# A change to a kernel

A Trainium2 kernel in raw Bass. Each change is traced through the code before it is run; then its result is given, and at the end why.

## The inputs

From the reference program:

~~~python
D_MODEL = 1024
BATCH = 1
SEQ = 512
DEPTH = 1
D_MIX = D_MODEL
D_HG = D_MIX // 2
HG_HEAD_DIM = 128
HG_HEADS = D_HG // HG_HEAD_DIM
D_RG = D_MIX - D_HG
RG_BLOCKS = 8
RG_BLOCK_DIM = D_RG // RG_BLOCKS
RG_CONV_W = 4
RG_CONV_LEFT = RG_CONV_W // 2
RG_C = 8.0
D_FF = 2816
CHUNK = 64
EPS = 1e-6
N_MOD = 9
IN_COLS = 5 * D_HG + 2 * D_RG
kernel_name = "hymba_hgrn2_rglru_macaron_adaln"
~~~

The reference program's inputs, by name, type and shape:

~~~text
x: float32 [1, 512, 1024]
c: float32 [1, 1024]
w_ada: float32 [1, 1024, 9216]
b_ada: float32 [1, 9216]
ffn1_norm: float32 [1, 1024]
ffn1_w1: float32 [1, 1024, 2816]
ffn1_w3: float32 [1, 1024, 2816]
ffn1_w2: float32 [1, 2816, 1024]
mix_norm: float32 [1, 1024]
w_in: float32 [1, 1024, 3584]
hg_lb_fwd: float32 [2, 512]
hg_lb_bwd: float32 [2, 512]
hg_out_norm: float32 [1, 128]
rg_conv_w: float32 [1, 4, 512]
rg_conv_b: float32 [1, 512]
rg_wa_fwd: float32 [1, 8, 64, 64]
rg_ba_fwd: float32 [1, 512]
rg_wx_fwd: float32 [1, 8, 64, 64]
rg_bx_fwd: float32 [1, 512]
rg_lam_fwd: float32 [1, 512]
rg_wa_bwd: float32 [1, 8, 64, 64]
rg_ba_bwd: float32 [1, 512]
rg_wx_bwd: float32 [1, 8, 64, 64]
rg_bx_bwd: float32 [1, 512]
rg_lam_bwd: float32 [1, 512]
w_out: float32 [1, 1024, 1024]
ffn2_norm: float32 [1, 1024]
ffn2_w1: float32 [1, 1024, 2816]
ffn2_w3: float32 [1, 1024, 2816]
ffn2_w2: float32 [1, 2816, 1024]
final_norm: float32 [1024]
~~~

## The kernel

This version passes the check below. Parts that the changes do not touch are left out, as marked.

~~~python
from contextlib import ExitStack
import numpy as np
import concourse.bass as bass
from concourse import mybir
F32 = mybir.dt.float32
F32R = mybir.dt.float32r
U8 = mybir.dt.uint8
ALU = mybir.AluOpType
# ... lines 9 to 14 stand in the diff
KF = FF // P
TC = T // P
HEADS = 4
RT = 4
# ... lines 19 to 21 left out
HALF_UNITS = KF // 2
PAIR_UNITS = HALF_UNITS - 4
LEVELS = (64, 32, 16, 8, 4, 2, 1)
U_FFN1 = 0
U_MIX = U_FFN1 + 3 * KF
N_Z = 28
U_OUT = U_MIX + N_Z
U_FFN2 = U_OUT + 8
# ... lines 30 to 36 left out
OUT_BLOCKS = ([(k, o) for k in range(6) for o in range(4)] + [(k, o) for k in range(5) for o in (4, 5)]
              + [(k, o) for k in (6, 7) for o in range(4)] + [(k, o) for k in (5, 6, 7) for o in (4, 5)]
              + [(k, o) for o in (6, 7) for k in range(KD)])
Z_COLUMN = {"q": 0, "f": 512, "b": 1024, "v": 1536, "g": 2048, "rx": 2560, "gate": 3072}
BLOCKS = 4
COLUMNS = 32
# ... lines 43 to 51 left out
def build(nc, xt, wu, wada, c_rows, vecs_in, bd_in, consts_in, out):
    with ExitStack() as ctx:
        place = [nc.sbuf_base + (-nc.sbuf_base) % 64]
        def at(name, shape, dt, offset):
            n = int(np.prod(shape[1:])) * (1 if dt == U8 else 4)
            return nc.alloc_sbuf_tensor_at(name, shape, dt, offset=offset), offset + (n + 63) // 64 * 64
# ... lines 58 to 60 left out
        def sem(name):
            return ctx.enter_context(nc.semaphore(name))
        x = sb("x", [P, KD, T])
        h_at = place[0]
        hhi = sb("hhi", [P, KD, T], F32R)
        hlo = sb("hlo", [P, KD, T], F32R)
# ... lines 67 to 70 left out
        ident = sb("ident", [P, P])
        ones = sb("ones", [P, P])
        epst = sb("epst", [P, 1])
        cs32 = sb("cs32", [P, KD, COLUMNS])
        mods = sb("mods", [P, N_MOD * KD])
        scale = sb("scale", [P, 3 * KD])
        gates = sb("gates", [P, 3 * KD])
        rms = sb("rms", [P, TC])
        rinv = sb("rinv", [P, TC])
        tmp = sb("tmp", [P, 2, T])
# ... lines 81 to 84 left out
        half_b, half_gain = small[:, 56:72], small[:, 72:73]
        arena = place[0]
# ... lines 87 to 94 left out
        sq, off = at("sq", [P, 4, T], F32, off)
        silu_sb, off = at("silu_sb", [P, T], F32, off)
        g32, off = at("g32", [P, T], F32, off)
        sq0, _ = at("sq0", [P, KD, T], F32, off)
        ada, off = at("ada", [P, 4, D], F32, off)
        rows, _ = at("rows", [P, 2, T], F32, off)
# ... lines 101 to 107 stand in the diff
        vn, off = at("vn", [P, TC, T], F32, off)
        pt, off = at("pt", [P, TC * TC, P], F32, off)
# ... lines 110 to 123 left out
        xc, off = at("xc", [P, RT, T], F32, off)
        rxp, off = at("rxp", [P, RT, T + 4], F32, off)
        hr, _ = at("hr", [P, RT, T], F32, off - RT * (T + 4) * 4)
        gg, _ = at("gg", [P, RT, T], F32, off)
        ra, off = at("ra", [P, RT, T], F32, off)
        on, _ = at("on", [P, HEADS, T], F32, off)
        rt, off = at("rt", [P, RT, T], F32, off)
        ri, off = at("ri", [P, RT, T], F32, off)
        mask_f = dif[:].rearrange("p a l t -> p (a l t)")[:, 0:7 * P]
        a2 = tmp
        bd, off = at("bd", [P, 4, RT, P], F32, off)
        psum = ctx.enter_context(nc.psum_tensor("psum", [P, 8, T], F32))
        bank = [psum[:, b, :] for b in range(8)]
        def modq(q):
            return bank[6][:, 4 + 4 * q:8 + 4 * q]
# ... lines 139 to 147 stand in the diff
        rows_done, rows_copied, rows_added = sem("rows_done"), sem("rows_copied"), sem("rows_added")
        block_summed, block_ready, cs32_zero = sem("block_summed"), sem("block_ready"), sem("cs32_zero")
        extra_loaded = [sem(f"extra_loaded{i}") for i in range(2)]
        ada_loaded = [sem(f"ada_loaded{i}") for i in range(4)]
        raw_loaded = [sem(f"raw_loaded{i}") for i in range(2)]
        hi_done, lo_done, unit_used = sem("hi_done"), sem("lo_done"), sem("unit_used")
        ones_set, cs_done, small_done = sem("ones_set"), sem("cs_done"), sem("small_done")
        ada_added, mod_ready = sem("ada_added"), sem("mod_ready")
        cols_ready = sem("cols_ready")
        c_loaded, csr_done = sem("c_loaded"), sem("csr_done")
        sq_done, sq_added, sq_used = sem("sq_done"), sem("sq_added"), sem("sq_used")
        rms_done, rinv_done = sem("rms_done"), sem("rinv_done")
        rb_done, htmp_done = sem("rb_done"), sem("htmp_done")
# ... lines 161 to 166 stand in the diff
        conv_step, xc_ready = sem("conv_step"), sem("xc_ready")
        gates_summed, gate_evac, tanh_done, a_done = sem("gates_summed"), sem("gate_evac"), sem("tanh_done"), sem("a_done")
        a2_done, one_a2, root_done = sem("a2_done"), sem("one_a2"), sem("root_done")
# ... lines 170 to 177 left out
        on_step, on_done, yrg_done, yhi_done, y_ready = (sem("on_step"), sem("on_done"), sem("yrg_done"),
                                                         sem("yhi_done"), sem("y_ready"))
        def vec(name, i=0, n=1):
            return vecs[:, VEC[name] + i:VEC[name] + i + n]
        def mod(name, i=0, n=1):
            m = MODS.index(name) * KD + i
            return mods[:, m:m + n]
        SHIFT = ("sh1", "sh2", "sh3")
        STEPS = 4 + len(LEVELS)
        STEPS_AT = ([[0], [1, 2]] + [[g + 1] for g in range(2, 10)],
                    [[0, 1], [2], [3, 4], [5, 6], [7], [8, 9], [10]])
# ... lines 189 to 196 stand in the diff
            else:
# ... lines 198 to 205 left out
        def _(sp_):
# ... lines 207 to 221 left out
            with sp_.Fori(2, N_UNITS // 2) as j:
                for s in range(2):
# ... lines 224 to 247 stand in the diff
            for k in range(8):
# ... lines 249 to 255 left out
                                   ).then_inc(ada_loaded[k % 4], 16)
# ... lines 257 to 263 stand in the diff
            def square_a(dr, ct):
                gi = RT * dr + ct
                pool.wait_ge(a_done, gi + 1)
# ... lines 267 to 277 left out
        def _(act):
            def hi(j, slot):
                act.wait_ge(raw_loaded[slot], 16 if isinstance(j, int) and j == 0 else 16 * j)
                if not (isinstance(j, int) and j == 0):
                    act.wait_ge(unit_used, 2 * j + (slot - 1))
                nc.scalar.activation(whi[:, slot, :], raw[:, slot, :], ACT.Copy).then_inc(hi_done, 1)
            def hi_u(u):
# ... lines 285 to 296 stand in the diff
            def hi_extra(slot):
                act.wait_ge(extra_loaded[slot], 16)
                nc.scalar.activation(whi2[:, slot, :], raw2[:, slot, :], ACT.Copy).then_inc(hi_done, 1)
            def first_h(d):
                act.wait_ge(block_ready, 2 * (d // 2) + 1)
                act.wait_ge(htmp_done, d + 1)
                nc.scalar.activation(hhi[:, d, :], tmp[:, d % 2, :], ACT.Identity, bias=mod("sh1", d)).then_inc(hhi_done, 1)
            def rows_copy(q):
                act.wait_ge(rows_done, 2 * q + 1)
# ... lines 306 to 316 stand in the diff
                nc.scalar.activation(whi[:, slot, :], raw[:, slot, :], ACT.Copy).then_inc(hi_done, 1)
            def up_step(n, f, fp, i):
                j = (U_FFN1, U_FFN2)[n] // 2 + 2 * i + fp
# ... lines 320 to 345 left out
            def ffn_down(n):
# ... lines 347 to 353 left out
                for half in range(2):
                    u = u0 + HALF_UNITS * half
                    hi_u(u + 2)
                    if half:
                        for d in range(4):
                            square(norm, d)
                    with act.Fori(0, (PAIR_UNITS if half else HALF_UNITS - 1) // 2) as i:
# ... lines 361 to 372 stand in the diff
            nc.scalar.preload_act_table(ACT.Sqrt)
            for d in range(KD):
# ... lines 375 to 381 stand in the diff
            first_h(1)
# ... lines 383 to 391 left out
            for d in range(6, 8):
# ... lines 393 to 399 stand in the diff
                return bank[m % 2]
            def z_post(m):
                what, i = Z_UNITS[m]
                hi_u(U_MIX + m + 2)
                if what == "v":
# ... lines 405 to 411 stand in the diff
                    nc.scalar.activation(rxp[:, i, 2:2 + T], src, ACT.Copy).then_inc(z_evac, 1)
                elif what == "g":
                    nc.scalar.activation(sg[:, i, :], src, ACT.Tanh, scale=0.5).then_inc(z_evac, 1)
                elif what == "gate":
                    act.wait_ge(rg_scanned, RT + i + 1)
                    nc.scalar.activation(gg[:, i, :], src, ACT.Copy).then_inc(z_evac, 1)
                else:
                    if what == "q" and i >= 2:
                        act.wait_ge(qk_done, 10 * (i - 1))
                        act.wait_ge(scored, STEPS * (i - 1))
                    slot = {"f": 0, "q": 1, "b": 2}[what]
                    nc.scalar.activation(w3[:, i % 2, slot, :], src, ACT.Tanh, scale=0.5).then_inc(z_evac, 1)
            def logs(h):
# ... lines 425 to 431 left out
                for lane in range(2):
# ... lines 433 to 435 left out
                    nc.scalar.activation(k, k, ACT.Identity, bias=omk[:, c:c + 1],
                                         scale=nomh[:, c:c + 1]).then_inc(k_done, 1)
            def gate_post(dr, ct):
                gi = RT * dr + ct
# ... lines 440 to 448 stand in the diff
                                     scale=sp4[:, gi:gi + 1]).then_inc(tanh_done, 1)
            def rg_exp(dr, ct):
                gi = RT * dr + ct
# ... lines 452 to 519 left out
            def y_upper(k):
                if k < RT:
                    act.wait_ge(yrg_done, k + 1)
                else:
                    act.wait_ge(on_done, k - 3)
# ... lines 525 to 531 stand in the diff
            for ct in range(1, RT):
                z_post(4 + ct)
# ... lines 534 to 607 left out
            y_upper(6)
# ... lines 609 to 621 stand in the diff
        def _(dve):
            def lo(j, slot):
                dve.wait_ge(hi_done, 2 * j + (slot + 1))
                nc.vector.tensor_tensor(wlo[:, slot, :], raw[:, slot, :], whi[:, slot, :],
                                        ALU.subtract).then_inc(lo_done, 1)
            def lo_u(u):
                if u < N_UNITS:
                    lo(u // 2, u % 2)
# ... lines 630 to 673 left out
            def lower_extra(slot):
                dve.wait_ge(hi_done, 3 + slot)
                nc.vector.tensor_tensor(wlo2[:, slot, :], raw2[:, slot, :], whi2[:, slot, :], ALU.subtract
                                        ).then_inc(lo_done, 1)
# ... lines 678 to 696 stand in the diff
                after_first = not (isinstance(f, int) and KF * n + f == 0)
# ... lines 698 to 714 left out
            def update(n, d, src):
                if n == 1:
                    dve.wait_ge(unit_used, U_OUT + max(OUT_BLOCKS.index((KD - 1, d)) // 8 + 1, 5 + (d > 1)))
                else:
                    dve.wait_ge(unit_used, (U_FFN1, U_FFN2)[n // 2] + 2 * KF + HALF_UNITS
# ... lines 720 to 725 stand in the diff
                nc.vector.tensor_scalar(gates[:, KD * n:KD * n + KD], mod(g, 0, KD), (0.5, 1.0, 0.5)[n], None,
                                        ALU.mult).then_inc(cols_ready, 1)
# ... lines 728 to 730 left out
            def ffn_down(n):
# ... lines 732 to 734 left out
                for half in range(2):
# ... lines 736 to 739 left out
                    if half:
                        for d in range(4):
                            update(branch, d, bank[4 + d])
                    with dve.Fori(0, (PAIR_UNITS if half else HALF_UNITS - 1) // 2) as i:
# ... lines 744 to 755 stand in the diff
            dve.wait_ge(vecs_loaded, 32)
# ... lines 757 to 823 left out
            with dve.Fori(8, KF // 2) as i:
# ... lines 825 to 831 stand in the diff
            conv = [0]
# ... lines 833 to 868 left out
            def z_post(m):
                what, i = Z_UNITS[m]
                lo_u(U_MIX + m + 2)
                if what in "qg":
                    dst = w3[:, i % 2, 1, :] if what == "q" else sg[:, i, :]
                    dve.wait_ge(z_evac, EVACS[m])
                    nc.vector.scalar_tensor_tensor(dst, dst, 1.0, bank[m % 2], ALU.add, ALU.mult).then_inc(zq_done, 1)
                if what in "fb":
                    t = w3[:, i % 2, 2 * "fb".index(what), :]
                    dve.wait_ge(z_evac, EVACS[m])
                    nc.vector.tensor_scalar(t, t, TANH_MIN, None, ALU.max).then_inc(clamped, 1)
# ... lines 880 to 963 left out
            def y_lower(k):
# ... lines 965 to 971 stand in the diff
                convolve(m - 2)
# ... lines 973 to 1072 left out
            o_norm(3)
            lo_u(U_OUT + 5)
# ... lines 1075 to 1097 stand in the diff
                a, b = up[:, slot, col:col + P], low[:, slot, col:col + P]
                nc.tensor.matmul(dst, a, rhi, start=start, stop=False)
                nc.tensor.matmul(dst, a, rlo, start=False, stop=False)
                return nc.tensor.matmul(dst, b, rhi, start=False, stop=stop)
# ... lines 1102 to 1118 stand in the diff
                    if not (isinstance(f, int) and f < 2) or n:
                        pe.wait_ge((silu_done, gate_prod)[s], f + (KF * n - 1))
# ... lines 1121 to 1123 left out
            def down_unit(half, slot, rhs, first, last, wait_for):
                wait_for()
                for t in range(2):
# ... lines 1127 to 1133 stand in the diff
            def ffn_down(n):
                u0 = (U_FFN1, U_FFN2)[n] + 2 * KF
                for half in range(2):
                    u = u0 + HALF_UNITS * half
                    def wait_for(u=u, half=half):
                        pe.wait_ge(lo_done, u + 1)
                        if half == 0:
                            pe.wait_ge(glo_done, KF * n + 2)
                            pe.wait_ge(mod_ready, N_MOD - 2)
# ... lines 1143 to 1149 stand in the diff
                                pe.wait_ge(lo_done, 2 * i + (v + 1))
                                if half == 0:
                                    pe.wait_ge(glo_done, 4 * i + (KF * n + 4 + 2 * s))
                            down_unit(half, v % 2, rhs_of(4 * i + (2 + 2 * s)), False, False, wait_in)
                    if half == 0:
                        for s in range(2):
                            v = u + HALF_UNITS - 2 + s
                            def wait_last(v=v, s=s):
# ... lines 1158 to 1194 stand in the diff
                                           start=True, stop=True)
                return ins
            def norm_rb(n):
                pe.wait_ge(rinv_done, n + 1)
                spread_roots(rb(n)).then_inc(rb_done, 1)
# ... lines 1200 to 1268 left out
            with pe.Fori(1, KF // 2) as i:
# ... lines 1270 to 1291 stand in the diff
                else:
                    if part == 0 and m >= 4:
                        pe.wait_ge(z_evac, EVACS[m - 2])
                        if Z_UNITS[m - 2] in QG_COUNT:
# ... lines 1296 to 1304 stand in the diff
                z_half(m, 1)
            def gate_sums(dr, ct):
                gi = RT * dr + ct
                pe.wait_ge(xc_ready, ct + 1)
                pe.wait_ge(mix_loaded, 48)
# ... lines 1310 to 1318 stand in the diff
                before = step_before(h, s, 2)
# ... lines 1320 to 1369 left out
            def out_blocks(first, behind):
                for n in range(first, behind):
                    k, o = OUT_BLOCKS[n]
                    u = U_OUT + n // 8
                    if n % 8 == 0:
                        pe.wait_ge(lo_done, u + 1)
                    if n == 0:
                        pe.wait_ge(z_evac, EVACS[-1])
# ... lines 1378 to 1391 stand in the diff
            for r in range(HEADS):
# ... lines 1393 to 1416 left out
            out_blocks(24, 26)
# ... lines 1418 to 1434 stand in the diff
    return b[k, o].reshape(-1, 8, P, P).transpose(0, 2, 1, 3).reshape(-1, P, UNIT)
# ... lines 1436 to 1467 left out
    bd = np.zeros((P, 4, RT, P), np.float32)
# ... lines 1469 to 1492 left out
~~~

## The check

Each version is built for the chip and then run in the instruction-level simulator with its race detector on. The run must end, and the outputs must be finite and agree with the reference within bounds. A version can fail by a data race, a semaphore race, a deadlock, NaN or inf, wrong values, a read of memory that it has not written, or a refusal by the build. The simulator fills memory that was never written with NaN and refuses most reads of bytes that still belong to an earlier tile.

## Change 1, to the kernel above

~~~diff
--- before.py
+++ after.py
@@ -9,6 +9,7 @@
 ACT = mybir.ActivationFunctionType
 P = 128
 T = 512
+HT = T // 2
 D = 1024
 FF = 2816
 KD = D // P
@@ -101,7 +102,7 @@
         off += 4 * D
         csr, off = at("csr", [P, D], F32, off)
         modt, off = at("modt", [P, KD], F32, off)
-        outt, _ = at("outt", [P, KD, T], F32, arena)
+        outt, _ = at("outt", [P, KD, T], F32, h_at)
         yhi, _ = at("yhi", [P, KD, T], F32R, h_at)
         ylo, _ = at("ylo", [P, KD, T], F32R, h_at + KD * T * 4)
         off = arena
@@ -139,9 +140,32 @@
         def of_block(t, q):
             return t[:, 0:2 * KD].rearrange("p (m d) -> p m d", m=2)[:, :, 2 * q:2 * q + 2]
         def sums(n):
-            return bank[(6, 6, 0, 6, 7)[n]][:, 0:TC]
+            return bank[6 if n == 0 else 7][:, 0:TC]
         def rb(n):
-            return bank[(7, 7, 1, 7, 7)[n]]
+            return bank[7]
+        def cols(hf):
+            return slice(hf * HT, hf * HT + HT)
+        def half_sums(n, hf):
+            return bank[((7, 3), (0, 3), (7, 3))[n - 1][hf]][:, 0:2]
+        def half_rb(n, hf):
+            return bank[((0, 1), (1, 4), (0, 1))[n - 1][hf]][:, 0:HT]
+        def half_out(n, d, hf):
+            return bank[((4, 5, 6, 4), (6, 7, 5, 6), (4, 5, 6, 4))[n - 1][2 * hf + d - 6]][:, 0:HT]
+        V_BANK = (2, 5, 6, 4)
+        def squares_at(n):
+            return KD + 10 * (n - 1)
+        def added_at(n):
+            return 4 + 3 * (n - 1)
+        def used_at(n):
+            return 3 + 4 * (n - 1)
+        def roots_at(n):
+            return 1 + 2 * (n - 1)
+        def x_at(n, d, hf=0):
+            return 10 * (n - 1) + d + 1 + 2 * hf
+        def tile_at(n, d, hf):
+            if n == 1:
+                return KD + (d + 5 if d >= 4 else d + 1 + 4 * hf)
+            return KD + 12 + d + 1 + KD * hf
         vecs_loaded, mix_loaded = sem("vecs_loaded"), sem("mix_loaded")
         x_loaded = [sem(f"x_loaded{i}") for i in range(4)]
         first_loaded = [sem(f"first_loaded{i}") for i in range(4 * BLOCKS)]
@@ -161,6 +185,7 @@
         hhi_done, hlo_done = sem("hhi_done"), sem("hlo_done")
         zq_done, gelu_done = sem("zq_done"), sem("gelu_done")
         silu_done, gate_prod, ghi_done, glo_done = sem("silu_done"), sem("gate_prod"), sem("ghi_done"), sem("glo_done")
+        half_done, x_part = sem("half_done"), sem("x_part")
         x_ready, out_ready, stored = sem("x_ready"), sem("out_ready"), sem("stored")
         masks_set = sem("masks_set")
         v_copied, z_evac, rxp_zero = sem("v_copied"), sem("z_evac"), sem("rxp_zero")
@@ -189,8 +214,8 @@
         QG_COUNT = {z: 1 + sum(w in "qg" for w, _ in Z_UNITS[:m]) for m, z in enumerate(Z_UNITS) if z[0] in "qg"}
         Z_ACT_AT = ((0, 2, 5, 6, 9), (1, 3, 4, 6, 9), (0, 3, 5, 6, 8))
         Z_DVE_AT = ((1, 3, 6, 8, 10), (2, 4, 5, 8, 10), (2, 4, 5, 8, 9))
-        def gate_bank(dr, ct):
-            return 6 - 4 * (dr and ct % 2)
+        def gate_bank(dr, ct, w):
+            return ((3, 7), (6, 7), (2, 3))[dr + (dr and ct % 2)][w]
         def evac_wait(eng, h, s):
             if s < 4:
                 eng.wait_ge(blk_copied, 4 * h + s + 1)
@@ -224,24 +249,22 @@
                     sp_.wait_ge(lo_done, 2 * j + (s - 1))
                     sp_.dma_start(raw[:, s, :], wu[bass.ds(2 * j + s, 1)].rearrange("a p n -> p (a n)")
                                   ).then_inc(raw_loaded[s], 16)
-            for d in range(KD):
-                sp_.wait_ge(out_ready, d + 1)
-                sp_.dma_start(out[d * P:(d + 1) * P, :], outt[:, d, :]).then_inc(stored, 16)
-            sp_.wait_ge(stored, 16 * KD)
+            for hf in range(2):
+                for d in range(KD):
+                    sp_.wait_ge(out_ready, KD * hf + d + 1)
+                    sp_.dma_start(out[d * P:(d + 1) * P, cols(hf)], outt[:, d, cols(hf)]).then_inc(stored, 16)
+            sp_.wait_ge(stored, 16 * 2 * KD)
         @block.gpsimd
         def _(pool):
             def add_squares(n, part):
                 if part == 0:
-                    pool.wait_ge(sq_done, KD * n + 4)
+                    pool.wait_ge(sq_done, squares_at(n) + 4)
                     nc.gpsimd.tensor_tensor(sq[:, 0:2, :], sq[:, 0:2, :], sq[:, 2:4, :], ALU.add).then_inc(sq_added, 1)
-                    pool.wait_ge(sq_added, 4 * n + 1)
+                    pool.wait_ge(sq_added, added_at(n) + 1)
                     nc.gpsimd.tensor_tensor(sq[:, 0, :], sq[:, 0, :], sq[:, 1, :], ALU.add).then_inc(sq_added, 1)
                 else:
-                    pool.wait_ge(sq_done, KD * n + 6)
+                    pool.wait_ge(sq_done, squares_at(n) + 6)
                     nc.gpsimd.tensor_tensor(sq[:, 0, :], sq[:, 0, :], sq[:, 1, :], ALU.add).then_inc(sq_added, 1)
-                    pool.wait_ge(sq_done, KD * n + 7)
-                    pool.wait_ge(sq_added, 4 * n + 3)
-                    nc.gpsimd.tensor_tensor(sq[:, 0, :], sq[:, 0, :], sq[:, 2, :], ALU.add).then_inc(sq_added, 1)
             pool.wait_ge(sq_used, 3)
             pool.wait_ge(first_loaded[-1], 16)
             pool.dma_start(csr[:], c_rows).then_inc(c_loaded, 16)
@@ -257,7 +280,7 @@
             add_squares(1, 0)
             add_squares(1, 1)
             pool.wait_ge(unit_used, U_MIX)
-            pool.wait_ge(sq_used, 3 * 2)
+            pool.wait_ge(sq_used, used_at(2))
             pool.dma_start(bd[:], bd_in).then_inc(mix_loaded, 16)
             pool.dma_start(mask_f, consts_in[:, P + T:P + T + 7 * P]).then_inc(mix_loaded, 16)
             pool.dma_start(resets[:], consts_in[:, P:P + T]).then_inc(mix_loaded, 16)
@@ -285,12 +308,19 @@
                 if u < N_UNITS:
                     hi(u // 2, u % 2)
             def square(n, d):
-                act.wait_ge(x_ready, KD * (n - 1) + d + 1)
-                act.wait_ge(sq_used, 3 * n + (d >= 4))
+                act.wait_ge(x_ready, x_at(n, d))
+                act.wait_ge(sq_used, used_at(n) + (d >= 4))
                 nc.scalar.activation(sq[:, d % 4, :], x[:, d, :], ACT.Square).then_inc(sq_done, 1)
-            def root(n):
-                act.wait_ge(sq_used, 3 * (n + 1))
-                nc.scalar.activation(rms[:], sums(n), ACT.Sqrt, bias=epst[:], scale=1.0 / D).then_inc(rms_done, 1)
+            def square_half(n, d, hf):
+                act.wait_ge(x_ready, x_at(n, d, hf))
+                nc.scalar.activation(sq[:, d % 4, cols(hf)], x[:, d, cols(hf)], ACT.Square).then_inc(sq_done, 1)
+            def root_half(n, hf):
+                act.wait_ge(sq_used, used_at(n) + 3 + hf)
+                nc.scalar.activation(rms[:, 2 * hf:2 * hf + 2], half_sums(n, hf), ACT.Sqrt, bias=epst[:],
+                                     scale=1.0 / D).then_inc(rms_done, 1)
+            def first_root():
+                act.wait_ge(sq_used, 3)
+                nc.scalar.activation(rms[:], sums(0), ACT.Sqrt, bias=epst[:], scale=1.0 / D).then_inc(rms_done, 1)
             def first_square(d):
                 act.wait_ge(x_loaded[d // 2], 16)
                 nc.scalar.activation(sq0[:, d, :], x[:, d, :], ACT.Square).then_inc(sq_done, 1)
@@ -306,11 +336,34 @@
                 if q >= 2:
                     act.wait_ge(block_summed, q - 1)
                 nc.scalar.activation(rows[:, q % 2, :], bank[4], ACT.Copy).then_inc(rows_copied, 1)
-            def h_upper(n):
-                for d in range(KD):
-                    act.wait_ge(htmp_done, KD * n + d + 1)
-                    nc.scalar.activation(hhi[:, d, :], tmp[:, d % 2, :], ACT.Identity,
-                                         bias=mod(SHIFT[n], d)).then_inc(hhi_done, 1)
+            def h_upper(n, d, hf):
+                act.wait_ge(htmp_done, tile_at(n, d, hf))
+                at_ = slice(0, T) if n == 1 and d >= 4 else cols(hf)
+                nc.scalar.activation(hhi[:, d, at_], tmp[:, d % 2, at_], ACT.Identity,
+                                     bias=mod(SHIFT[n], d)).then_inc(hhi_done, 1)
+            def turn(n, u):
+                for d in (6, 7):
+                    square_half(n, d, 0)
+                root_half(n, 0)
+                if n < 3:
+                    hi_u(u)
+                square_half(n, 6, 1)
+                if n < 3:
+                    for d in range(3):
+                        h_upper(n, d, 0)
+                square_half(n, 7, 1)
+                if n < 3:
+                    h_upper(n, 3, 0)
+                    hi_u(u + 1)
+                root_half(n, 1)
+                if n == 2:
+                    for d in range(4, KD):
+                        h_upper(n, d, 0)
+                if n < 3:
+                    for d in range(KD):
+                        h_upper(n, d, 1)
+                        if n == 1 and d == 4:
+                            hi_u(u + 2)
             def hi_second(slot):
                 act.wait_ge(raw_loaded[slot], 32)
                 act.wait_ge(unit_used, slot + 1)
@@ -361,12 +414,10 @@
                         for s in range(2):
                             v = u + 3 + s
                             hi(i + v // 2, v % 2)
-                for d in range(4, KD):
-                    if d < 7:
-                        hi_u(u + PAIR_UNITS + d - 2)
+                for d in (4, 5):
+                    hi_u(u + PAIR_UNITS + d - 2)
                     square(norm, d)
-                root(norm)
-                hi_u(u + HALF_UNITS + 1)
+                turn(norm, u + HALF_UNITS)
             act.wait_ge(vecs_loaded, 32)
             act.wait_ge(cs32_zero, 1)
             nc.scalar.activation(cs32[:, :, 0], vec("c", 0, 8), ACT.Silu).then_inc(cs_done, 1)
@@ -375,7 +426,7 @@
                 first_square(d)
             act.wait_ge(ones_set, 2)
             rows_copy(0)
-            root(0)
+            first_root()
             hi(0, 0)
             hi(0, 1)
             first_h(0)
@@ -393,7 +444,6 @@
                 first_h(d)
             ffn_up(0)
             ffn_down(0)
-            h_upper(1)
             zi = {u: m for m, u in enumerate(Z_UNITS)}
             def z_bank(m):
                 act.wait_ge(unit_used, U_MIX + m + 1)
@@ -405,7 +455,7 @@
                     if i == 3:
                         act.wait_ge(unit_used, U_MIX + m + 1)
                         for c in range(TC):
-                            nc.scalar.activation(vn[:, c, :], bank[2 + c], ACT.Copy, scale=0.5).then_inc(v_copied, 1)
+                            nc.scalar.activation(vn[:, c, :], bank[V_BANK[c]], ACT.Copy, scale=0.5).then_inc(v_copied, 1)
                     return
                 src = z_bank(m)
                 if what == "rx":
@@ -440,9 +490,9 @@
                 act.wait_ge(gates_summed, gi + 1)
                 if dr:
                     act.wait_ge(rg_scanned, ct + 1)
-                nc.scalar.activation(ra[:, ct, :], bank[gate_bank(dr, ct)], ACT.Tanh, bias=half_b[:, gi:gi + 1],
+                nc.scalar.activation(ra[:, ct, :], bank[gate_bank(dr, ct, 0)], ACT.Tanh, bias=half_b[:, gi:gi + 1],
                                      scale=0.5).then_inc(gate_evac, 1)
-                nc.scalar.activation(ri[:, ct, :], bank[gate_bank(dr, ct) + 1], ACT.Tanh, bias=half_b[:, 8 + gi:9 + gi],
+                nc.scalar.activation(ri[:, ct, :], bank[gate_bank(dr, ct, 1)], ACT.Tanh, bias=half_b[:, 8 + gi:9 + gi],
                                      scale=0.5).then_inc(gate_evac, 1)
                 act.wait_ge(gate_evac, 2 * gi + 1)
                 nc.scalar.activation(rt[:, ct, :], ra[:, ct, :], ACT.Tanh, bias=sp4[:, gi:gi + 1],
@@ -525,7 +575,7 @@
                 act.wait_ge(unit_used, U_OUT)
                 src = hr[:, k, :] if k < RT else on[:, k - RT, :]
                 nc.scalar.activation(yhi[:, k, :], src, ACT.Copy).then_inc(yhi_done, 1)
-            for m in range(5):
+            for m in range(1, 5):
                 z_post(m)
             act.wait_ge(small_done, 2)
             gate_post(0, 0)
@@ -609,13 +659,11 @@
             o_root(3)
             hi_u(U_OUT + 5)
             y_upper(7)
-            for d in range(KD):
-                if d in (0, 2, 4):
+            for d in range(6):
+                if d in (0, 2):
                     hi_u(U_OUT + 6 + d // 2)
                 square(2, d)
-            root(2)
-            hi_u(U_OUT + 9)
-            h_upper(2)
+            turn(2, U_OUT + 8)
             ffn_up(1)
             ffn_down(1)
         @block.vector
@@ -678,19 +726,58 @@
             def rms_inverse(n, done, r_done):
                 dve.wait_ge(done, n + 1)
                 nc.vector.reciprocal(rinv[:], rms[:]).then_inc(r_done, 1)
-            def h_split(n):
-                dve.wait_ge(rb_done, n + 1)
-                dve.wait_ge(cols_ready, 2 * n)
+            def inverse_half(n, hf):
+                dve.wait_ge(rms_done, roots_at(n) + hf + 1)
+                nc.vector.reciprocal(rinv[:, 2 * hf:2 * hf + 2], rms[:, 2 * hf:2 * hf + 2]).then_inc(rinv_done, 1)
+            def h_scaled(n, d, hf):
+                if d == 0:
+                    dve.wait_ge(rb_done, roots_at(n) + hf + 1)
+                    dve.wait_ge(cols_ready, 2 * n)
+                if d >= 2:
+                    dve.wait_ge(hlo_done, tile_at(n, d - 2, 1 if n == 1 and d >= 4 else hf))
+                by = scale[:, KD * n + d:KD * n + d + 1]
+                if n == 1 and d >= 4:
+                    two = [t.rearrange("p (h t) -> p h t", h=2) for t in (tmp[:, d % 2, :], x[:, d, :])]
+                    nc.vector.scalar_tensor_tensor(two[0], two[1], by, psum[:, 0:2, 0:HT], ALU.mult, ALU.mult
+                                                   ).then_inc(htmp_done, 1)
+                else:
+                    nc.vector.scalar_tensor_tensor(tmp[:, d % 2, cols(hf)], x[:, d, cols(hf)], by, half_rb(n, hf), ALU.mult,
+                                                   ALU.mult).then_inc(htmp_done, 1)
+            def h_lower(n, d, hf):
+                dve.wait_ge(hhi_done, tile_at(n, d, hf))
+                at_ = slice(0, T) if n == 1 and d >= 4 else cols(hf)
+                nc.vector.scalar_tensor_tensor(hlo[:, d, at_], tmp[:, d % 2, at_], mod(SHIFT[n], d), hhi[:, d, at_], ALU.add,
+                                               ALU.subtract).then_inc(hlo_done, 1)
+            def turn(n, branch, u):
+                update_half(branch, 6, 0)
+                update_half(branch, 7, 0)
+                inverse_half(n, 0)
+                update_half(branch, 6, 1)
+                h_scaled(n, 0, 0)
+                h_scaled(n, 1, 0)
+                lo_u(u)
+                h_lower(n, 0, 0)
+                h_scaled(n, 2, 0)
+                h_lower(n, 1, 0)
+                update_half(branch, 7, 1)
+                h_scaled(n, 3, 0)
+                h_lower(n, 2, 0)
+                h_lower(n, 3, 0)
+                inverse_half(n, 1)
+                lo_u(u + 1)
+                if n == 2:
+                    for d in range(4, KD + 1):
+                        if d < KD:
+                            h_scaled(n, d, 0)
+                        if d > 4:
+                            h_lower(n, d - 1, 0)
                 for d in range(KD + 1):
+                    if n == 1 and d == 6:
+                        lo_u(u + 2)
                     if d < KD:
-                        if d >= 2:
-                            dve.wait_ge(hlo_done, KD * n + d - 1)
-                        nc.vector.scalar_tensor_tensor(tmp[:, d % 2, :], x[:, d, :], scale[:, KD * n + d:KD * n + d + 1],
-                                                       rb(n), ALU.mult, ALU.mult).then_inc(htmp_done, 1)
+                        h_scaled(n, d, 1)
                     if d:
-                        dve.wait_ge(hhi_done, KD * n + d)
-                        nc.vector.scalar_tensor_tensor(hlo[:, d - 1, :], tmp[:, (d - 1) % 2, :], mod(SHIFT[n], d - 1),
-                                                       hhi[:, d - 1, :], ALU.add, ALU.subtract).then_inc(hlo_done, 1)
+                        h_lower(n, d - 1, 1)
             def up_step(n, f, fp, i, mod_j=None):
                 j = (U_FFN1, U_FFN2)[n] // 2 + 2 * i + fp
                 ks = range(4 * fp, 4 * fp + 4) if mod_j is not None else ()
@@ -720,6 +807,21 @@
                                 + (0 if d < 4 else PAIR_UNITS + d - 3))
                 nc.vector.scalar_tensor_tensor(x[:, d, :], src, gates[:, KD * n + d:KD * n + d + 1], x[:, d, :],
                                                ALU.mult, ALU.add).then_inc(x_ready, 1)
+            def update_part(n, d):
+                dve.wait_ge(unit_used, (U_FFN1, U_FFN2)[n // 2] + 2 * KF + HALF_UNITS + PAIR_UNITS)
+                nc.vector.scalar_tensor_tensor(x[:, d, :], bank[d - 4], gates[:, KD * n + d:KD * n + d + 1], x[:, d, :],
+                                               ALU.mult, ALU.add).then_inc(x_part, 1)
+            def update_half(n, d, hf):
+                if hf == 0:
+                    dve.wait_ge(half_done, 2 * n + d - 5)
+                elif n == 1:
+                    dve.wait_ge(unit_used, U_OUT + d + 1)
+                else:
+                    dve.wait_ge(unit_used, (U_FFN1, U_FFN2)[n // 2] + 2 * KF + HALF_UNITS + PAIR_UNITS + d - 3)
+                if n != 1:
+                    dve.wait_ge(x_part, n + d - 5)
+                nc.vector.scalar_tensor_tensor(x[:, d, cols(hf)], half_out(n + 1, d, hf), gates[:, KD * n + d:KD * n + d + 1],
+                                               x[:, d, cols(hf)], ALU.mult, ALU.add).then_inc(x_ready, 1)
             def columns(n):
                 g, sc = ("g1", "g2", "g3")[n], ("sc2", "sc3")[n] if n < 2 else None
                 dve.wait_ge(mod_ready, N_MOD - 2)
@@ -744,12 +846,13 @@
                         for s in range(2):
                             v = u + 3 + s
                             lo(i + v // 2, v % 2)
-                for d in range(4, KD):
-                    if d < 7:
-                        lo_u(u + PAIR_UNITS + d - 2)
+                update_part(branch, 6)
+                update_part(branch, 7)
+                for d in (4, 5):
+                    lo_u(u + PAIR_UNITS + d - 2)
                     update(branch, d, bank[d - 4])
-                rms_inverse((1, 3)[n], rms_done, rinv_done)
-                lo_u(u + HALF_UNITS + 1)
+                if n == 0:
+                    turn(1, 0, u + HALF_UNITS)
             nc.vector.memset(ones[:], 1.0).then_inc(ones_set, 1)
             nc.vector.memset(epst[:], EPS).then_inc(ones_set, 1)
             nc.vector.memset(cs32[:], 0.0).then_inc(cs32_zero, 1)
@@ -825,7 +928,6 @@
                 for fp in range(2):
                     up_step(0, 2 * i + fp, fp, i)
             ffn_down(0)
-            h_split(1)
             zi = {u: m for m, u in enumerate(Z_UNITS)}
             nc.vector.memset(rxp[:, :, 0:2], 0.0).then_inc(rxp_zero, 1)
             nc.vector.memset(rxp[:, :, 2 + T:4 + T], 0.0).then_inc(rxp_zero, 1)
@@ -965,7 +1067,6 @@
                 dve.wait_ge(yhi_done, k + 1)
                 src = hr[:, k, :] if k < RT else on[:, k - RT, :]
                 nc.vector.tensor_tensor(ylo[:, k, :], src, yhi[:, k, :], ALU.subtract).then_inc(y_ready, 1)
-            z_post(0)
             z_post(1)
             for m in range(2, 6):
                 z_post(m)
@@ -1075,23 +1176,34 @@
             y_lower(7)
             columns(1)
             dve.wait_ge(cols_ready, 4)
-            for d in range(KD):
-                if d in (0, 4, 7):
-                    lo_u(U_OUT + (6 if d == 0 else 7 if d == 4 else 8))
+            for d in range(6):
+                if d in (0, 4):
+                    lo_u(U_OUT + 6 + d // 4)
                 update(1, d, bank[d])
-            rms_inverse(2, rms_done, rinv_done)
-            lo_u(U_OUT + 9)
-            h_split(2)
+            turn(2, 1, U_OUT + 8)
             for fp in range(2):
                 up_step(1, fp, fp, 0)
             with dve.Fori(1, KF // 2) as i:
                 for fp in range(2):
                     up_step(1, 2 * i + fp, fp, i)
             ffn_down(1)
-            dve.wait_ge(rb_done, 4)
+            def final(d, hf):
+                if d == 0:
+                    dve.wait_ge(rb_done, roots_at(3) + hf + 1)
+                nc.vector.scalar_tensor_tensor(outt[:, d, cols(hf)], x[:, d, cols(hf)], vec("norm3", d), half_rb(3, hf),
+                                               ALU.mult, ALU.mult).then_inc(out_ready, 1)
+            update_half(2, 6, 0)
+            update_half(2, 7, 0)
+            inverse_half(3, 0)
+            update_half(2, 6, 1)
+            for d in range(6):
+                final(d, 0)
+            update_half(2, 7, 1)
+            final(6, 0)
+            final(7, 0)
+            inverse_half(3, 1)
             for d in range(KD):
-                nc.vector.scalar_tensor_tensor(outt[:, d, :], x[:, d, :], vec("norm3", d), rb(3), ALU.mult,
-                                               ALU.mult).then_inc(out_ready, 1)
+                final(d, 1)
         @block.tensor
         def _(pe):
             def three(dst, slot, col, rhi, rlo, start, stop, up=whi, low=wlo):
@@ -1102,17 +1214,23 @@
             def up_step(n, f, fp, i):
                 j = (U_FFN1, U_FFN2)[n] // 2 + 2 * i + fp
                 if isinstance(f, int) and f == 0:
-                    for t in range(KD + 2):
-                        for s, k in ((0, t), (1, t - 2)):
-                            if not 0 <= k < KD:
-                                continue
-                            if k == 0:
-                                pe.wait_ge(lo_done, 2 * j + 1 + s)
-                            if s == 0:
-                                pe.wait_ge(hlo_done, KD * (0, 2)[n] + k + 1)
-                            ins = three(bank[2 * s], s, k * P, hhi[:, k, :], hlo[:, k, :], k == 0, k == KD - 1)
-                            if k == KD - 1:
-                                ins.then_inc(unit_used, 1)
+                    for hf in range(2):
+                        for t in range(KD + 2):
+                            for s, k in ((0, t), (1, t - 2)):
+                                if not 0 <= k < KD:
+                                    continue
+                                if k == 0:
+                                    pe.wait_ge(lo_done, 2 * j + 1 + s)
+                                if s == 0:
+                                    pe.wait_ge(hlo_done, tile_at(2, k, hf))
+                                ins = three(bank[2 * s][:, cols(hf)], s, k * P, hhi[:, k, cols(hf)], hlo[:, k, cols(hf)],
+                                            k == 0, k == KD - 1)
+                                if hf and k == KD - 1:
+                                    ins.then_inc(unit_used, 1)
+                            if hf == 0 and t == 2:
+                                half_sums_of(2, 1)
+                            if hf == 0 and t == 5:
+                                half_rb_of(2, 1)
                     return
                 for s in range(2):
                     pe.wait_ge(lo_done, 2 * j + (s + 1))
@@ -1127,7 +1245,7 @@
                     rhi, rlo = rhs(t)
                     for d in range(4):
                         ins = three(bank[(4, 0)[half] + d], slot, (4 * t + d) * P, rhi, rlo, first and t == 0,
-                                    last and t == 1)
+                                    last and t == 1 and (half == 0 or d >= 2))
                 ins.then_inc(unit_used, 1)
             def rhs_of(k):
                 return lambda t: tuple(g[:, bass.ds(k + t, 1), :].rearrange("p a t -> p (a t)") for g in (ghi, glo))
@@ -1143,7 +1261,7 @@
                         else:
                             pe.wait_ge(glo_done, KF * n + KF)
                     down_unit(half, u % 2, rhs_of(0), True, False, wait_for)
-                    with pe.Fori(0, (PAIR_UNITS - 1 if half else HALF_UNITS - 3) // 2) as i:
+                    with pe.Fori(0, (PAIR_UNITS - 3 if half else HALF_UNITS - 3) // 2) as i:
                         for s in range(2):
                             v = u + 1 + s
                             def wait_in(v=v, s=s, half=half):
@@ -1158,37 +1276,67 @@
                                 pe.wait_ge(lo_done, v + 1)
                                 pe.wait_ge(glo_done, KF * n + KF - 2 + 2 * s)
                             down_unit(0, v % 2, rhs_of(KF - 4 + 2 * s), False, s == 1, wait_last)
-                norm_sums((1, 3)[n], 0)
-                for d in range(4):
-                    v = u0 + HALF_UNITS + PAIR_UNITS + d
-                    pe.wait_ge(lo_done, v + 1)
+                for s in range(2):
+                    v = u0 + HALF_UNITS + PAIR_UNITS - 2 + s
+                    def wait_pair(v=v):
+                        pe.wait_ge(lo_done, v + 1)
+                    down_unit(1, v % 2, rhs_of(2 * PAIR_UNITS - 4 + 2 * s), False, s == 1, wait_pair)
+                norm = (1, 3)[n]
+                norm_sums(norm, 0)
+                def unit_of(d):
+                    return u0 + HALF_UNITS + PAIR_UNITS + d - 4
+                def last_blocks(d, hf, ks):
+                    v = unit_of(d)
+                    if (d, hf) == (7, 1):
+                        pe.wait_ge(x_ready, x_at(norm, 6))
+                    for k in ks:
+                        rhi, rlo = (r[:, cols(hf)] for r in rhs_of(KF - 8 + k)(0))
+                        ins = three(half_out(norm, d, hf), v % 2, k * P, rhi, rlo, k == 0, k == 7)
+                    return ins
+                for d in (4, 5):
+                    pe.wait_ge(lo_done, unit_of(d) + 1)
                     for k in range(8):
                         rhi, rlo = rhs_of(KF - 8 + k)(0)
-                        ins = three(bank[d], v % 2, k * P, rhi, rlo, False, k == 7)
+                        ins = three(bank[d - 4], unit_of(d) % 2, k * P, rhi, rlo, False, k == 7)
                     ins.then_inc(unit_used, 1)
+                for d in (6, 7):
+                    pe.wait_ge(lo_done, unit_of(d) + 1)
+                    last_blocks(d, 0, range(8)).then_inc(half_done, 1)
+                    if d == 6:
+                        norm_sums(norm, 1)
+                last_blocks(6, 1, range(4))
+                half_sums_of(norm, 0)
+                last_blocks(6, 1, range(4, 8)).then_inc(unit_used, 1)
+                last_blocks(7, 1, range(2))
+                half_rb_of(norm, 0)
+                last_blocks(7, 1, range(2, 8)).then_inc(unit_used, 1)
             def norm_sums(n, part):
-                if part == 0 and n:
-                    pe.wait_ge(x_ready, KD * (n - 1) + 4)
-                if part < 2:
-                    pe.wait_ge(sq_added, 4 * n + 2 + 2 * part)
-                else:
-                    pe.wait_ge(sq_done, KD * n + 8)
-                slot = (0, 0, 3)[part]
+                if part == 0:
+                    pe.wait_ge(x_ready, x_at(n, 3))
+                    if n != 2:
+                        pe.wait_ge(x_part, n + 1)
+                pe.wait_ge(sq_added, added_at(n) + 2 + part)
                 for c in range(TC):
-                    ins = nc.tensor.matmul(sums(n)[:, c:c + 1], sq[:, slot, c * P:(c + 1) * P], ones[:, 0:1],
-                                           start=(part == 0 and c == 0), stop=(part == 2), skip_group_check=True)
+                    ins = nc.tensor.matmul(half_sums(n, c // 2)[:, c % 2:c % 2 + 1], sq[:, 0, c * P:(c + 1) * P], ones[:, 0:1],
+                                           start=(part == 0 and c % 2 == 0), stop=False, skip_group_check=True)
                 ins.then_inc(sq_used, 1)
+            def half_sums_of(n, hf):
+                pe.wait_ge(sq_done, squares_at(n) + 8 + 2 * hf)
+                for slot in (2, 3):
+                    for c in (2 * hf, 2 * hf + 1):
+                        ins = nc.tensor.matmul(half_sums(n, hf)[:, c % 2:c % 2 + 1], sq[:, slot, c * P:(c + 1) * P], ones[:, 0:1],
+                                               start=False, stop=(slot == 3), skip_group_check=True)
+                ins.then_inc(sq_used, 1)
+            def half_rb_of(n, hf):
+                pe.wait_ge(rinv_done, roots_at(n) + hf + 1)
+                for c in range(2):
+                    i = 2 * hf + c
+                    ins = nc.tensor.matmul(half_rb(n, hf)[:, c * P:(c + 1) * P], rinv[:, i:i + 1].broadcast_to([P, P]), ident[:],
+                                           start=True, stop=True)
+                ins.then_inc(rb_done, 1)
             def keep_busy(b, n):
                 for _ in range(n):
                     nc.tensor.matmul(bank[b][:, 0:P], ident[:], ones[:], start=True, stop=True)
-            def norm_turn(n, b):
-                norm_sums(n, 1)
-                keep_busy(b, 3)
-                norm_sums(n, 2)
-                keep_busy(b, 5)
-                norm_rb(n)
-                if n < 3:
-                    keep_busy(b, 11)
             def spread_roots(dst):
                 for c in range(TC):
                     ins = nc.tensor.matmul(dst[:, c * P:(c + 1) * P], rinv[:, c:c + 1].broadcast_to([P, P]), ident[:],
@@ -1270,22 +1418,18 @@
                 for fp in range(2):
                     up_step(0, 2 * i + fp, fp, i)
             ffn_down(0)
-            norm_turn(1, 5)
             zi = {u: m for m, u in enumerate(Z_UNITS)}
-            def z_half(m, part):
+            def z_half(m, part, hf=0):
                 u = U_MIX + m
                 what, i = Z_UNITS[m]
                 if part == 0:
                     pe.wait_ge(lo_done, u + 1)
                 if what == "v":
                     k = 2 * i + part
-                    if i == 0:
-                        pe.wait_ge(hlo_done, KD + k + 1)
-                    elif part == 0:
-                        pe.wait_ge(hlo_done, KD + 2 * i + 2)
+                    pe.wait_ge(hlo_done, tile_at(1, k, hf))
                     a, b = (w[:, u % 2, part * T:(part + 1) * T] for w in (whi, wlo))
-                    for c in range(TC):
-                        dst, cc = bank[2 + c], slice(c * P, (c + 1) * P)
+                    for c in range(TC) if i >= 2 else (2 * hf, 2 * hf + 1):
+                        dst, cc = bank[V_BANK[c]], slice(c * P, (c + 1) * P)
                         nc.tensor.matmul(dst, hhi[:, k, cc], a, start=(k == 0), stop=False)
                         nc.tensor.matmul(dst, hhi[:, k, cc], b, start=False, stop=False)
                         ins = nc.tensor.matmul(dst, hlo[:, k, cc], a, start=False, stop=(k == KD - 1))
@@ -1296,9 +1440,9 @@
                             pe.wait_ge(zq_done, QG_COUNT[Z_UNITS[m - 2]])
                     for k in range(4 * part, 4 * part + 4):
                         if m == 2:
-                            pe.wait_ge(hlo_done, KD + k + 1)
+                            pe.wait_ge(hlo_done, tile_at(1, k, 1))
                         ins = three(bank[m % 2], u % 2, k * P, hhi[:, k, :], hlo[:, k, :], k == 0, k == KD - 1)
-                if part == 1:
+                if part == 1 and (m >= 2 or hf):
                     ins.then_inc(unit_used, 1)
             def z_unit(m):
                 z_half(m, 0)
@@ -1310,9 +1454,9 @@
                 if gi:
                     pe.wait_ge(gate_evac, 2 * (gi - (dr and ct > 0)))
                 if dr:
-                    pe.wait_ge(v_copied, 2)
+                    pe.wait_ge(v_copied, TC)
                 for w in range(2):
-                    ins = nc.tensor.matmul(bank[gate_bank(dr, ct) + w], bd[:, 2 * dr + w, ct, :], xc[:, ct, :],
+                    ins = nc.tensor.matmul(bank[gate_bank(dr, ct, w)], bd[:, 2 * dr + w, ct, :], xc[:, ct, :],
                                            start=True, stop=True)
                 ins.then_inc(gates_summed, 1)
             def scores(h, s):
@@ -1378,14 +1522,19 @@
                         pe.wait_ge(gate_evac, 16)
                     if n == OUT_BLOCKS.index((0, 4)):
                         evac_wait(pe, 3, STEPS - 1)
-                    if n == OUT_BLOCKS.index((0, 6)):
-                        pe.wait_ge(on_done, HEADS)
                     if o == 0:
                         pe.wait_ge(y_ready, k + 1)
                     ins = three(bank[o], u % 2, n % 8 * P, yhi[:, k, :], ylo[:, k, :], k == 0, k == KD - 1)
                     if n % 8 == 7:
                         ins.then_inc(unit_used, 1)
-            for m in range(13):
+            z_half(0, 0)
+            half_sums_of(1, 1)
+            z_half(0, 1)
+            half_rb_of(1, 1)
+            for m, hf in ((1, 0), (0, 1), (1, 1)):
+                for part in range(2):
+                    z_half(m, part, hf)
+            for m in range(2, 13):
                 z_unit(m)
                 if 4 <= m < 8:
                     gate_sums(0, m - 4)
@@ -1418,17 +1567,35 @@
             o_sums(3)
             out_blocks(26, 28)
             o_rb(3)
-            out_blocks(28, 58)
+            out_blocks(28, 48)
+            pe.wait_ge(on_done, HEADS)
+            def last_blocks(o, hf, ks):
+                if hf:
+                    pe.wait_ge(x_ready, x_at(2, o - 1))
+                for k in ks:
+                    ins = three(half_out(2, o, hf), o % 2, k * P, yhi[:, k, cols(hf)], ylo[:, k, cols(hf)], k == 0, k == KD - 1)
+                return ins
+            for o in (6, 7):
+                pe.wait_ge(lo_done, U_OUT + o + 1)
+                last_blocks(o, 0, range(KD)).then_inc(half_done, 1)
             norm_sums(2, 0)
-            out_blocks(58, 64)
-            norm_turn(2, 2)
+            norm_sums(2, 1)
+            last_blocks(6, 1, range(4))
+            half_sums_of(2, 0)
+            last_blocks(6, 1, range(4, KD)).then_inc(unit_used, 1)
+            last_blocks(7, 1, range(2))
+            half_rb_of(2, 0)
+            last_blocks(7, 1, range(2, KD)).then_inc(unit_used, 1)
             for fp in range(2):
                 up_step(1, fp, fp, 0)
             with pe.Fori(1, KF // 2) as i:
                 for fp in range(2):
                     up_step(1, 2 * i + fp, fp, i)
             ffn_down(1)
-            norm_turn(3, 5)
+            keep_busy(3, 4)
+            half_sums_of(3, 1)
+            keep_busy(3, 4)
+            half_rb_of(3, 1)
 def _block_units(w, blocks):
     b = w.reshape(-1, P, KD, P).transpose(0, 2, 1, 3)
     k, o = (np.array(v) for v in zip(*blocks))
~~~

### Trace

1. The hunks in order.
- HT = 256.
- `outt` moves from `arena` to `h_at`.
- New helpers: `half_sums`, `half_rb`, `half_out`, `V_BANK`, and counter bases for `sq_done`, `sq_added`, `sq_used`, `x_ready`, `hlo_done`.
- New semaphores `half_done` and `x_part`. `gate_bank` takes `w`.
- SP stores 16 half tiles.
- Pool drops one add per norm.
- ACT: `square_half`, `root_half`, `h_upper(n, d, hf)`, `turn`; v evacuates from `V_BANK`; `z_post(0)` is dropped.
- DVE: `inverse_half`, `h_scaled`, `h_lower`, `turn`, `update_part`, `update_half`, `final`.
- PE: FFN2's first up units run by halves; `last_blocks`, `half_sums_of`, `half_rb_of`; the first z units and the tail of the out projection run by halves.

2. `x_ready` and the square counters. Each norm gets six full updates and four half updates, so 10. `x_at(n,6)` is the 7th, (7,0) the 8th, (6,1) the 9th and (7,1) the 10th, which is the DVE order. `sq_done` also gains 10 per norm after 8. `sq_used` gains 2 from `norm_sums` and 2 from `half_sums_of`, matching `used_at` 3, 7, 11. `sq_added` gains 3, matching `added_at` 4, 7, 10. The producers of norm 0's four are not printed, but the old `4 * n + 1` used the same base. `rms_done`, `rinv_done` and `rb_done` gain 2 per norm, as `roots_at` says.

3. Tile counts. Norm 1 makes d 0..3 half 0 (9..12), d 0..3 half 1 (13..16), d 4..7 whole (17..20). Norm 2 makes 21..28 and 29..36. `tile_at` returns those numbers, and ACT and DVE visit the tiles in that order.

4. Are the slots of `sq` overwritten early? `square(n,4)` waits for `used_at(n) + 1`, after `norm_sums(n,0)` has read slot 0. That matmul waited on Pool's two adds, which read slots 1 to 3. The halves of d 6 and 7 follow `square(n,5)` on ACT and write slots 2 and 3. The `sq_used` wait closes this.

5. Does `hhi` of norm 2 overwrite `yhi`, at the same address? Half 0 is written after `half_rb_of(2, 0)`, when PE still has `last_blocks(7, 1, range(2, KD))` to run. That reads `cols(1)` only, and its `cols(0)` reads came earlier. Half 1 follows `half_rb_of(2, 1)`, behind every out matmul. The columns are disjoint. `outt` over `hhi` is written after FFN2's up units have long been consumed.

6. FFN tail banks. `half_out(1)` is banks 4, 5, 6, 4. `norm_sums(1,0)` waits `x_ready` 4 and `x_part` 2, so banks 4 to 7 and 2, 3 are read out before reuse. The second use of bank 4 waits `x_at(norm, 6)`. The pair loop gives 1 + 2*2 + 2 = 7 units, equal to `PAIR_UNITS`.

7. Norm 1's broadcast banks. `half_rb(1, 0)` is bank 0 and `half_rb(1, 1)` is bank 1; they were bank 7 before. For d >= 4, DVE reads both: `psum[:, 0:2, 0:HT]`. The z units use `bank[m % 2]`, so who orders z unit m = 2, which writes bank 0, behind those reads?
- m = 0 and 1 are v units: only the v branch uses `hf`, and they write `V_BANK`. `for m in range(2, 6): z_post(m)` with `convolve(m - 2)`, and the branch `if m == 2:` outside the v case, place rx unit 0 at m = 2. The `Z_UNITS` list itself is not printed.
- PE's waits for m = 2, k = 0: `pe.wait_ge(lo_done, u + 1)` with u = 68, so 69, and `pe.wait_ge(hlo_done, tile_at(1, k, 1))` = 13. The `z_evac` wait applies only for m >= 4.

8. DVE's loop in `turn(1, 0, 66)` by hand.
- d = 4: `h_scaled(4)`, `h_lower(3)` (hlo_done 16).
- d = 5: `h_scaled(5)`, `h_lower(4)` (17).
- d = 6: `lo_u(u + 2)` is unit 68, posting lo_done 69; only then `h_scaled(6)`, which reads banks 0 and 1; then `h_lower(5)`.
- d = 7: `h_scaled(7)` reads banks 0 and 1 again.

When lo_done reaches 69, hlo_done is already 17. PE has what m = 1 needs (tiles to 16), and ACT has made unit 68's upper part after `unit_used` 67. PE may therefore start `three(bank[0], ...)` over all 512 columns with `start=True`, while `h_scaled(6)` and `h_scaled(7)` still have to read the root broadcast in bank 0. No later wait stands in between: k = 1..3 ask for 14 to 16, already posted, and k = 0 alone overwrites bank 0. The Trainium skill's PSUM page says a TensorE write and a VectorE read of one bank and quadrant at once collide, with no hardware arbitration. This is an unordered PSUM write and read.

9. V banks: half 0 uses banks 2 and 5, half 1 uses 6 and 4. Bank 4 was read by `update_half(0,7,1)`, before `inverse_half(1,1)`; the hlo waits order it.

10. Norm 2 and FFN2's first up pair. PE at hf = 0, t = 2 runs (s, k) = (1, 0), which waits `lo_done` 2*51 + 2 = 104, unit 103. Only after that inner loop comes `half_sums_of(2, 1)`. DVE makes unit 103 by `lo_u(u + 1)` after `inverse_half(2, 1)`, which waits `rms_done` 5. ACT's fifth root waits `sq_used` 11, whose last increment is that `half_sums_of(2, 1)`. So PE, ACT and DVE wait in a ring: a certain hang, but later in the run than step 8.

11. Norm 1's PE order has no such ring: `half_sums_of(1, 1)` follows `z_half(0, 0)`, which needs only unit 66 and tiles 9 and 10, and DVE makes unit 66 before `inverse_half(1, 1)`.

12. Two faults stand. The bank 0 overlap of rx unit 0 with `h_scaled(1, 6)` and `h_scaled(1, 7)` comes at the end of FFN1 and is unordered on every schedule. The ring at norm 2 is also certain but reached only after the whole mixer. The forecast is a race reported on PSUM bank 0, with the hang as the alternative should the race go unreported.

Verdict before the run: it fails with a data race (chance of passing: 3 in 100).

### Result

The version failed with a data race.

~~~text
PsumBankConflict: PSUM bank conflict (core 0): PE WRITE(psum) and the earlier DVE READ(psum) both use PSUM bank 0, partitions 0-31, and nothing orders them: the earlier instruction is DVE instruction #338 and engine PE is only synchronized with DVE instructions through #337.
Prior Instruction I-1924 : DVE TensorScalarPtr wait:S[hlo_done]>=17 out=[dt.float32@tmp_65_set:[[1024, 128], [1, 512]]] in=[dt.float32@x_49_set+3072:[[4096, 128], [1, 512]], dt.float32@scale_61_set+14:[[24, 128], [1, 1]], dt.float32@psum_set:[[4096, 128], [512, 2], [1, 256]]] op0=AluOpType.mult reverse0=False op1=AluOpType.mult reverse1=False apply_transpose=False is_tensor_scalar_addr=False is_scalar_tensor_tensor=True is_tensor_tensor_scan=False negate_second_output=False  update:S[htmp_done]++1
Current Instruction I-3896 :  PE Matmult wait:S[hlo_done]>=13 out=[dt.float32@psum_set:[[4096, 128], [1, 512]]] in=[dt.float32r@hhi_50_set:[[4096, 128], [1, 512]], dt.float32r@whi_53_set:[[2048, 128], [1, 128]]] start_tensor_calc=True stop_tensor_calc=False tile_size=(128, 128) tile_position=(0, 0) 
~~~

## Trying a fix

Steps 7 and 8: PE I-3896, waiting only for `hlo_done` 13, meets DVE #338, `h_scaled(1, 6, 1)`. PE needs `htmp_done` 20. Step 10's ring needs `half_sums_of(2, 1)` one turn earlier. Unnoticed: `keep_busy(3, 4)` overwrites norm 3's sums in bank 3; bank 2 is free.

~~~diff
--- before.py
+++ after.py
@@ -1228,5 +1228,5 @@
                                 if hf and k == KD - 1:
                                     ins.then_inc(unit_used, 1)
-                            if hf == 0 and t == 2:
+                            if hf == 0 and t == 1:
                                 half_sums_of(2, 1)
                             if hf == 0 and t == 5:
@@ -1441,4 +1441,6 @@
                     for k in range(4 * part, 4 * part + 4):
                         if m == 2:
+                            if k == 0:
+                                pe.wait_ge(htmp_done, tile_at(1, KD - 1, 1))
                             pe.wait_ge(hlo_done, tile_at(1, k, 1))
                         ins = three(bank[m % 2], u % 2, k * P, hhi[:, k, :], hlo[:, k, :], k == 0, k == KD - 1)
@@ -1593,7 +1595,7 @@
                     up_step(1, 2 * i + fp, fp, i)
             ffn_down(1)
-            keep_busy(3, 4)
+            keep_busy(2, 4)
             half_sums_of(3, 1)
-            keep_busy(3, 4)
+            keep_busy(2, 4)
             half_rb_of(3, 1)
 def _block_units(w, blocks):
~~~

`htmp_done` 20 is posted by `h_scaled(1, 7, 1)`, the last reader of banks 0 and 1, and nothing before it on DVE needs unit m = 2. With the sums after t = 1, PE has not yet asked for `lo_done` 104, so the ring opens. Bank 2 was read out before `x_part` 4, which PE has waited for. The remaining risk is a bank conflict or a count in left-out mixer lines, since the banks of v and the gates moved. Chance of passing: 80 in 100.

The patched version passed the check.

The run confirms that the three hunks together pass; no run tested the ring or `keep_busy` hunk alone, and the patched version was not run on a chip. The `htmp_done` wait cures the race, giving up only the overlap of rx unit 0 with norm 1's last two `h_scaled` calls and the `h_lower` between them. Issuing `lo_u(u + 2)` after `h_scaled(1, 7, 1)` would by the code also order it; that was not run. "nothing before it on DVE needs unit m = 2" means its matmuls: `lo_u(u + 2)` makes unit 68, waiting only for ACT's upper part.

## Why change 1 failed

The rule is the check's: two engines may not use the same partitions of one bank with nothing ordering them; here both cover all 128. The Trainium skill's PSUM page adds that colliding readers mostly get wrong data, and the matmul also overwrites values still needed, so a chip's output can be wrong (not run). Before the change, the norm 1 broadcast lay in bank 7 through `rb(n)`, and DVE made unit 68 only in `z_post(0)`, after `h_split(1)`.

The trace in hindsight. The forecast was right, and step 8 decided it.

Step 11 is false in "tiles 9 and 10": `z_half(0, 0)` has k = 2*0 + 0 = 0 and needs tile 9; tile 10 belongs to `z_half(0, 1)`. No ring follows either way.

Step 7 inferred the unit order from the printed loops, `Z_UNITS` being left out; the message bears out a write to bank 0 at m = 2. Its "only the v branch uses `hf`" overlooks the guard `if part == 1 and (m >= 2 or hf)`; the inference stands.

Step 10's ring recounts from the code (lo_done 104, rms_done 5, sq_used 11), but no run reached it unpatched.

Step 12's "Two faults stand" misses one: `keep_busy(3, 4)` starts new matmuls over columns 0 to 127 of bank 3, where norm 3 keeps its half 1 sums in columns 0 and 1. That too is read from the code and was never seen failing.

To carry over. When a broadcast moves to another PSUM bank, list the next matmuls into that bank and compare every semaphore value they wait for with the last reader's place on its own queue. A weight unit released before that reader does not order the matmul behind it. Filler matmuls such as those of `keep_busy` belong in that list; they can also overwrite PE's own partial sums, which queue order does not prevent.
